# A change to a kernel

A Trainium2 kernel in raw Bass. Each change is traced through the code before it is run; then its result is given, and at the end why.

## The inputs

From the reference program:

~~~python
D_MODEL = 2048
BATCH = 1
SEQ = 256
DEPTH = 1
MEM_LEN = 256
ROPE_THETA = 500000.0
EPS = 1e-6
Q_BLOCK = 128
NEG = -1e30
NSA_HEADS = 16
NSA_KV_HEADS = 4
NSA_HPG = NSA_HEADS // NSA_KV_HEADS
NSA_DK = 96
NSA_DV = 64
NSA_ROT = NSA_DK // 4
CMP_BLOCK = 32
CMP_STRIDE = 16
SEL_BLOCK = 64
SEL_TOPK = 16
WINDOW = 512
MLA_HEADS = 16
MLA_NOPE = 64
MLA_ROPE = 32
MLA_DV = 64
MLA_Q_RANK = 512
MLA_KV_RANK = 256
XA_HEADS = 4
XA_DIM = 128
D_FF = 4 * D_MODEL
SPLITS = (NSA_HEADS * NSA_DK,
          NSA_KV_HEADS * NSA_DK, NSA_KV_HEADS * NSA_DV,
          NSA_KV_HEADS * NSA_DK, NSA_KV_HEADS * NSA_DV,
          NSA_KV_HEADS * NSA_DK, NSA_KV_HEADS * NSA_DV,
          NSA_HEADS * 3,
          MLA_Q_RANK, MLA_KV_RANK, MLA_ROPE,
          D_MODEL, D_MODEL)
D_IN = (NSA_HEADS * NSA_DK + 3 * NSA_KV_HEADS * (NSA_DK + NSA_DV) + NSA_HEADS * 3
        + MLA_Q_RANK + MLA_KV_RANK + MLA_ROPE + 2 * D_MODEL)
PLE_DIM = 256
HEAD_DIM = 128
ATTN_HEADS = 8
def setup_inputs(seed=0):
    out = dict(first_inputs(seed))
    for name, value in second_inputs(seed + 1).items():
        if name != "x":
            out[name + "_2"] = value
    return out
def setup_inputs(seed=0):
    import zlib
    import numpy as np
    out = dict(_drawn_inputs(seed))
    spreads = {}
    factors = {'g_mix': 7.244,
     'cmp_pos_k': 8.0,
     'cmp_pos_v': 8.0,
     'mla_g_q': 8.0,
     'mla_g_kv': 8.0,
     'g_xattn': 8.0,
     'g_mem': 8.0,
     'g_mlp': 2.667,
     'q_norm_2': 8.0,
     'k_norm_2': 8.0,
     'g_ret_2': 3.051,
     'g_ple_2': 22.522,
     'b_ple_gate_2': 200.0}
    for name, (base, spread) in spreads.items():
        noise = np.random.default_rng([zlib.crc32(name.encode()), seed]).standard_normal(out[name].shape)
        drawn = base * np.exp(spread * noise) if base else spread * noise
        out[name] = __import__('jax').numpy.asarray(drawn.astype(out[name].dtype))
    for name, factor in factors.items():
        out[name] = (out[name] * factor).astype(out[name].dtype)
    return out
~~~

## The kernel

This version passes the check below. Parts that the changes do not touch are left out, as marked.

~~~python
from contextlib import ExitStack
from dataclasses import dataclass
import numpy as np
import concourse.bass as bass
from concourse import mybir
F32 = mybir.dt.float32
F32R = mybir.dt.float32r
BF16 = mybir.dt.bfloat16
ALU = mybir.AluOpType
ACT = mybir.ActivationFunctionType
AX = mybir.AxisListType
ds = bass.ds
P = 128
# ... lines 14 to 17 left out
COLS = 512
# ... lines 19 to 68 left out
GAIN_AT = {g: KT * n for n, g in enumerate(GAINS)}
# ... lines 70 to 89 left out
    for name, (at, n) in CONST.items():
# ... lines 91 to 102 left out
    for name, (at, n) in CONST2.items():
        two[:, at:at + n] = np.asarray(parts[name], f32).reshape(P, n)
    return one, two
class Walk:
    def __init__(self):
        self.n = dict(group=0, chunk=0, turn=0, link=0, used=0, double=0, built=0, plain=0, ff=0, gud=0)
# ... lines 109 to 113 left out
def plan_items():
    items = []
    def add(kind, **what):
        n = sum(x["kind"] == kind for x in items)
        p = sum(x["kind"] == "attn" for x in items)
        u = sum(x["kind"] in ("attn", "cmp") for x in items)
        items.append(dict(kind=kind, n=n, p=p, u=u, **what))
# ... lines 121 to 125 left out
        kind, g = groups[i]
        return [("q", kind, g, i % 2), ("k", kind, g, i % 2)]
    for what, kind, g, slot in preps(0):
        last = add("prep", what=what, fam=kind, g=g, slot=slot)
    for i, (kind, g) in enumerate(groups):
        nxt, need = preps(i + 1), last + 1
        if nxt:
            what, k2, g2, s2 = nxt.pop(0)
            last = add("prep", what=what, fam=k2, g=g2, slot=s2)
        if kind == "nsa":
            todo = [(pair, br) for br in (1, 2) for pair in (0, 1)]
        else:
            todo = [(pair, 0) for pair in (0, 1)]
        for j, (pair, br) in enumerate(todo):
            if kind == "nsa" and j == 2:
                add("cmp", g=g, slot=i % 2)
            add("attn", fam=kind, g=g, slot=i % 2, pair=pair, br=br, need=need)
            if nxt and j == 0:
# ... lines 144 to 150 stand in the diff
    return [sum(NTILE[k] for k in plan[:n]) for n in range(len(plan) + 1)]
def step_item(plan):
    return [n + plan[:n].count("S") for n in range(len(plan) + 1)]
def item_kinds():
    kinds, loads, ring, mark = [], [], [], {}
    def plain(n, slots=(0, 1)):
        kinds.extend("W" * n)
        loads.extend([1] * n)
        ring.extend([slots] * n)
    def double(plan, slots, dmas=1):
        for step in plan:
            kinds.extend("BT" if step == "S" else "W")
            loads.extend([dmas, 0] if step == "S" else [dmas])
            ring.extend([slots] * (2 if step == "S" else 1))
    plain(119)
    mark["ff"] = len(kinds)
    for n in range(FF_BLOCKS):
        for _ in range(2):
            double(FF1_PLAN, (0, 1, 2))
        mark["ff1_end"] = len(kinds)
        for _ in range(2):
            double(FF2_PLAN, (0, 1, 2))
    mark["in2"] = len(kinds)
    plain(14 * 4 + 4 * 4)
# ... lines 175 to 183 stand in the diff
SUMS_BEFORE = [KINDS[:g].count("T") for g in range(len(KINDS) + 1)]
ITEM_OF = [g for g in range(len(KINDS)) if KINDS[g] != "T"]
SLOTS = 5
SUM_ITEM = [g for g in range(len(KINDS)) if KINDS[g] == "T"]
GUD_SUMS = SUMS_BEFORE[MARK["gud"]]
def load_of(g):
    return g - SUMS_BEFORE[g] - (KINDS[g] == "T")
def load_slots():
    slot, before, landed, held, turn = [], [], [], {}, 0
    for n, g in enumerate(ITEM_OF):
        turn = 0 if n == 0 or RING[g] != RING[ITEM_OF[n - 1]] else turn + 1
        at = RING[g][turn % len(RING[g])]
# ... lines 196 to 203 left out
class Tiles:
# ... lines 205 to 210 left out
    def part(self, pairs):
        return slice(self.at(pairs[0]), self.at(pairs[-1] + 1))
# ... lines 213 to 217 left out
def score_cols(it, t):
    if it["fam"] == "nsa" and it["br"] == 1:
        return ((16, 16 + P), (32 + P, 32 + 3 * P))[t]
    bs = [b for b, (tq, _) in enumerate(BLOCKS[it["fam"]]) if tq == t]
    return bs[0] * P, (bs[-1] + 1) * P
def build(nc, a, out):
# ... lines 224 to 226 left out
    with ctx:
        base = -(-nc.sbuf_base // 64) * 64
        KB = 1024
        def sb(name, shape, dtype, at):
            assert at % 4 == 0
            return nc.alloc_sbuf_tensor_at(name, shape, dtype, offset=base + at)
# ... lines 233 to 236 left out
        A_AT, B_AT, H_AT, W_AT = 64 * KB, 96 * KB, 128 * KB, 144 * KB
        ahi = sb("ahi", [P, KT, SEQ], F32R, A_AT)
        alo = sb("alo", [P, KT, SEQ], F32R, A_AT + 16 * KB)
        bhi = sb("bhi", [P, KT, SEQ], F32R, B_AT)
        blo = sb("blo", [P, KT, SEQ], F32R, B_AT + 16 * KB)
        h = sb("h", [P, TT, D], F32, H_AT)
        qkv = sb("qkv", [P, TT, QKV], F32, W_AT)
        P_AT = W_AT + 34464
        prob = sb("prob", [P, 2, 2, CAUSAL], F32, P_AT)
        probT = sb("probT", [P, 2, 2, CAUSAL], F32, P_AT + 6 * KB)
        prob3 = sb("prob3", [P, 2, CAUSAL], F32, B_AT + 5 * KB)
        probT3 = sb("probT3", [P, 2, CAUSAL], F32, B_AT + 28 * KB)
# ... lines 249 to 256 left out
        kcat = sb("kcat", [P, TT, HEADS, DK], F32, B_AT + 16 * KB)
        vm = sb("vm", [P, TT, HEADS * DV], F32, B_AT + 8 * KB)
        bdv = sb("bdv", [P, KVH, HPG * DV], F32, B_AT)
        w1k = sb("w1k", [DK, CB, DK], F32, B_AT)
        vST = sb("vST", [2 * DV, 2, KVH * SEQ // CS, CS // 2], F32, B_AT + 12 * KB)
        k1T = sb("k1T", [DK, KVH, SEQ], F32, B_AT + 20 * KB)
        k2T = sb("k2T", [DK, KVH, SEQ], F32, B_AT + 24 * KB)
# ... lines 264 to 268 left out
        mixed = sb("mixed", [P, TT, D], F32, W_AT)
        mhi = sb("mhi", [P, KT, SEQ], F32R, W_AT + 16 * KB)
        mlo = sb("mlo", [P, KT, SEQ], F32R, W_AT + 32 * KB)
        sga = sb("sga", [P, TT, COLS], F32, W_AT + 48 * KB)
        sgb = sb("sgb", [P, TT, COLS], F32, W_AT + 52 * KB)
        memt = sb("memt", [P, TT, D], F32, W_AT)
        kvx = sb("kvx", [P, TT, 2 * XW], F32, W_AT + 16 * KB)
        qx = sb("qx", [P, TT, XW], F32, W_AT + 24 * KB)
        qTx = sb("qTx", [P, 1, 4 * SEQ], F32, W_AT + 28 * KB)
        kTx = sb("kTx", [P, 1, 4 * SEQ], F32, W_AT + 32 * KB)
        probx = sb("probx", [P, 2, 2, COLS], F32, W_AT + 36 * KB)
        probTx = sb("probTx", [P, 2, 2, COLS], F32, W_AT + 44 * KB)
        ox = sb("ox", [P, TT, XW], F32, W_AT + 52 * KB)
        ohi = sb("ohi", [P, GKT, SEQ], F32R, W_AT + 24 * KB)
        olo = sb("olo", [P, GKT, SEQ], F32R, W_AT + 28 * KB)
        def tiles(name, plan, hi_at, lo_at):
            shape = [P, tile_at(plan)[-1], P]
            return Tiles(plan, sb(name + "_hi", shape, F32R, hi_at), sb(name + "_lo", shape, F32R, lo_at),
                         sb(name + "_f", shape, F32, lo_at))
        tile_bytes = lambda plan: tile_at(plan)[-1] * P * 4
# ... lines 289 to 295 stand in the diff
        gud_e = [sb("gud_e0", [P, TT, COLS], F32, W_AT), sb("gud_e1", [P, TT, COLS], F32, W_AT + 4 * KB)]
        raws = [raw[:, 0, :], raw[:, 1, :], sb("raw2", [P, GSIZE], F32, E_AT + 4 * KB)[:, :]]
        raws += [sb(f"raw{n}", [P, GSIZE], F32, W_AT + 41 * KB + 512 + 8 * KB * (n - 3))[:, :] for n in (3, 4)]
        raw_of = lambda n: raws[SLOT[n]]
        gfin = sb("gfin", [P, D], F32, B_AT)
        z = sb("z", [P, TT, 6 * W2], F32, W_AT)
        rg = sb("rg", [P, TT, W2], F32, B_AT)
        con2 = sb("con2", [P, NCONST2], F32, B_AT + 8 * KB)
        tmp2 = sb("tmp2", [P, TT, W2], F32, B_AT + 22 * KB)
        qkg = sb("qkg", [P, 2, D2], F32, B_AT + 30 * KB)
        mqk = sb("mqk", [P, 2, 2 * SEQ], F32, B_AT)
        mprob = sb("mprob", [P, 2, CAUSAL], F32, B_AT + 4 * KB)
        rqk = sb("rqk", [P, 2, 2 * SEQ], F32, W_AT + 48 * KB)
        pT2 = sb("pT2", [P, 2, CAUSAL], F32, W_AT + 52 * KB)
        xhi = sb("xhi", [P, GKT, SEQ], F32R, W_AT + 48 * KB)
        xlo = sb("xlo", [P, GKT, SEQ], F32R, W_AT + 52 * KB)
        pin = sb("pin", [P, TT, PLE], F32, W_AT + 42 * KB)
        bple = sb("bple", [P, D], F32, W_AT + 48 * KB)
        pr = sb("pr", [P, TT, D], F32, W_AT + 16 * KB)
        gt = [sb(f"gt{n}", [P, TT, COLS], F32, W_AT + 32 * KB + 4 * KB * n) for n in range(2)]
        gu = [sb(f"gu{n}", [P, TT, COLS], F32, W_AT + 40 * KB + 4 * KB * n) for n in range(2)]
# ... lines 317 to 339 left out
        rtmp2 = nc.alloc_sbuf_tensor_at("rtmp2", [P, 4, HEADS * ROPE // 2], F32, offset=base + B_AT + 28 * KB)
        pc_s = sc("pc_s", [TT, HPG, NC])
        pc = nc.alloc_sbuf_tensor_at("pc", [P, TT, HPG, 32], F32, offset=base + B_AT + 4 * KB)
        pcT = nc.alloc_sbuf_tensor_at("pcT", [P, TT, P], F32, offset=base + B_AT + 31 * KB)
# ... lines 344 to 358 left out
        def sem(name):
            return ctx.enter_context(nc.semaphore(name))
        x_in = [sem(f"x_in{n}") for n in range(4)]
        first_in = [sem(f"first_in{k}") for k in range(GKT - 1)]
        warm, first_turn, first_whi, first_wlo, first_ahi, first_lo = map(sem, ("warm", "first_turn", "first_whi", "first_wlo", "first_ahi", "first_lo"))
        half_done, half_logit, half_sig, half_ready = map(sem, (
            "half_done", "half_logit", "half_sig", "half_ready"))
        const_in, gmix_in, gains_in, cmpw_in, h_in, mem_in = map(sem, (
            "const_in", "gmix_in", "gains_in", "cmpw_in", "h_in", "mem_in"))
        gfin_in, con2_in, ple_in, out_done, setup = map(sem, (
            "gfin_in", "con2_in", "ple_in", "out_done", "setup"))
        raw_in = [sem(f"raw_in{s}") for s in range(SLOTS)]
        w_hi, w_lo, mm_done = sem("w_hi"), sem("w_lo"), sem("mm_done")
        acc_free = [sem(f"acc_free{s}") for s in range(2)]
        turn_ready, turn_hi, turned = sem("turn_ready"), sem("turn_hi"), sem("turned")
        small_ready = sem("small_ready")
        ssq_done, var_ready, rstd_ready = sem("ssq_done"), sem("var_ready"), sem("rstd_ready")
        h_ready = sem("h_ready")
        ff_hid, relu_done, h2_ready = sem("ff_hid"), sem("relu_done"), sem("h2_ready")
        a_link, v_link = sem("a_link"), sem("v_link")
        cmp_t, cmp_pos, cmp_h, cmp_in, cmp_th, cmp_g, cmp_o, cmp_end = map(sem, (
            "cmp_t", "cmp_pos", "cmp_h", "cmp_in", "cmp_th", "cmp_g", "cmp_o", "cmp_end"))
        mla_ready, gsig_ready = sem("mla_ready"), sem("gsig_ready")
        front, prep_done, exp_done = sem("front"), sem("prep_done"), sem("exp_done")
        cmp_mask, cmp_sub, cmp_exp = sem("cmp_mask"), sem("cmp_sub"), sem("cmp_exp")
        cmp_p, cmp_pt, cmp_pts, cmp_pv, cmp_done = map(sem, (
            "cmp_p", "cmp_pt", "cmp_pts", "cmp_pv", "cmp_done"))
        max_done, pt_done, pv_done, o_done = map(sem, ("max_done", "pt_done", "pv_done", "o_done"))
        pts_done, ptv_done = sem("pts_done"), sem("ptv_done")
        scaled, o_hi, o_lo = sem("scaled"), sem("o_hi"), sem("o_lo")
        mo_scaled, mo_hi, mo_lo = sem("mo_scaled"), sem("mo_hi"), sem("mo_lo")
        qk_var, qk_rstd, qk_ready, r_var, r_rstd, r_ready = map(sem, (
            "qk_var", "qk_rstd", "qk_ready", "r_var", "r_rstd", "r_ready"))
        gate_sig, out_ready, z_rstd = sem("gate_sig"), sem("out_ready"), sem("z_rstd")
        fill_free, gate_b0 = sem("fill_free"), sem("gate_b0")
        mm_half, w_hi_half = sem("mm_half"), sem("w_hi_half")
        pre_in, pre_sum = sem("pre_in"), sem("pre_sum")
        t_sum, t_hi, f_in, f_sum = sem("t_sum"), sem("t_hi"), sem("f_in"), sem("f_sum")
        bank_done, s1_out, q_free, silu_done, gud_hid = map(sem, (
            "bank_done", "s1_out", "q_free", "silu_done", "gud_hid"))
        xa_front, xa_prep, xa_max, xa_exp, xa_pt, xa_pts, xa_ptv, xa_v, xa_pv, xa_o = map(sem, (
            "xa_front", "xa_prep", "xa_max", "xa_exp", "xa_pt", "xa_pts", "xa_ptv", "xa_v", "xa_pv", "xa_o"))
        mo_turn, mo_heads, mo_front, mo_max, mo_exp, mo_pt, mo_pts, mo_ptv, mo_pv, mo_o = map(sem, (
            "mo_turn", "mo_heads", "mo_front", "mo_max", "mo_exp", "mo_pt", "mo_pts", "mo_ptv", "mo_pv", "mo_o"))
        re_turn, re_heads, re_front, re_dec, re_pv, re_o = map(sem, (
            "re_turn", "re_heads", "re_front", "re_dec", "re_pv", "re_o"))
        def ktiles(w):
            return w.rearrange("(kt p) n -> p kt n", p=P)
        win, win2 = ktiles(a["w_in"]), ktiles(a["w_in_2"])
# ... lines 408 to 428 left out
        def fill_plan():
# ... lines 430 to 434 left out
            assert sum(plan.values()) == FILL_UNITS
# ... lines 436 to 454 left out
        def fronts(m):
            return sum(it["kind"] != "cmp" for it in items[:m + 1])
# ... lines 457 to 467 left out
        def col(n):
            return slice(n * COLS, (n + 1) * COLS)
        LAST = ((0, col(3)), (1, slice(3 * COLS, 3 * COLS + COLS // 2)),
                (1, slice(3 * COLS + COLS // 2, 4 * COLS)))
# ... lines 472 to 477 left out
        BUILD = ({2: "in", 3: "sum", 4: "rest"}, {4: "in", 5: "sum rest"}, {5: "in sum", 6: "rest"},
                 {7: "in sum", 8: "rest"})
        def build_hooks(pairs, what):
# ... lines 481 to 484 left out
            for n, p in enumerate(pairs):
# ... lines 486 to 493 left out
        def _(sp):
            w = Walk()
            def room(n):
                if BEFORE[n] is not None:
# ... lines 498 to 500 left out
                    else:
                        sp.wait_ge(w_lo, g + 1)
# ... lines 503 to 511 left out
            def load_pair(src1, src2, c, step):
                n = w.n["group"]
                room(n)
                into = raw_of(n).rearrange("p (k f n) -> p k f n", k=2, f=2)
                for f, src in enumerate((src1, src2)):
                    ks = 1 if f and GUD_PLAN[step] == "S" else 2
                    sp.dma_start(into[:, 0:ks, f, :], src[:, 2 * step:2 * step + ks, c:c + COLS]
# ... lines 519 to 548 left out
            for c in range(3):
                group(ktiles(a["mla_w_uq"]), c * COLS, 0)
            for name in ("mla_w_uk", "mla_w_uv"):
                group(ktiles(a[name]), 0, 0, 2, 2 * COLS)
            wna, wml = ktiles(a["w_o_nsa"]), ktiles(a["w_o_mla"])
# ... lines 554 to 565 left out
            w.loop(2, first=1, body=lambda i: [chunks(ktiles(a["w_out"]), i * 2 * COLS + (j - 2) * COLS, 0) for j in range(2)])
            chunks(ktiles(a["xa_wkv"]), 0, 0)
            chunks(ktiles(a["xa_wq"]), 0, 0)
            for half in range(2):
                for kt in range(0, KT, FILL_KT):
                    group(ktiles(a["xa_wkv"]), XW + half * FILL_COLS, kt, FILL_KT, FILL_COLS)
            for c in range(4):
                group(ktiles(a["xa_wo"]), c * COLS, 0)
            f1, f2 = ktiles(a["w_ff1"]), a["w_ff2"]
            def ff(b):
                for c in range(2):
                    at = (b - 1) * 4 * COLS + c * 2 * COLS
                    for step in range(KT // 2):
                        wide(f1[:, 2 * step:2 * step + 2, at:at + 2 * COLS])
                for c in range(2):
                    for step in range(KT // 2):
                        at = ((b - 1) * KT + 2 * step) * P
# ... lines 583 to 587 left out
            w.loop(2, first=1, body=lambda i: [chunks(ktiles(a["w_o_2"]), i * 2 * COLS + (j - 2) * COLS, 0) for j in range(2)])
            wg, wu, wd = ktiles(a["w_gate_2"]), ktiles(a["w_up_2"]), a["w_down_2"]
            def gud(b, pairs=4):
                for c in range(pairs):
                    for step in range(len(GUD_PLAN)):
                        load_pair(wg, wu, b * 4 * COLS + (c - 4) * COLS, step)
                for c in range(4):
                    for k in range(0, 4 * pairs, GKT):
# ... lines 596 to 600 left out
            for c in range(2):
                group(ktiles(a["w_ple_proj_2"]), c * 2 * COLS, 0, 2, 2 * COLS)
            w.loop(2, first=1, body=lambda i: [chunks(ktiles(a["w_ple_gate_2"]), i * 2 * COLS + (j - 2) * COLS, 0)
# ... lines 604 to 607 left out
            for n, (t, c) in enumerate(LAST):
# ... lines 609 to 612 left out
        def _(pool):
            with nc.allow_non_contiguous_dma(reason="small rows"):
                pool.wait_ge(mm_done, 2)
                for n, g in list(enumerate(GAINS))[1:]:
# ... lines 617 to 631 left out
                pool.dma_start(memt[:, :, :], tok(a["mem"])).then_inc(mem_in, 16)
                pool.wait_ge(mm_done, MARK["ff1_end"])
                pool.dma_start(gfin[:, :], a["g_final"].rearrange("(a n) -> a n", a=1).to_broadcast([P, D])
                               ).then_inc(gfin_in, 16)
                pool.wait_ge(mm_done, MARK["in2"] + 5)
                pool.dma_start(con2[:, :], a["const2"]).then_inc(con2_in, 16)
                for n, g in enumerate(("q_norm_2", "k_norm_2")):
# ... lines 639 to 659 stand in the diff
                               ).then_inc(ple_in, 16)
                pool.dma_start(pin[:, :, :], tok(a["p_2"])).then_inc(ple_in, 16)
        @block.tensor
        def _(pe):
            w = Walk()
            def turn(srcs, wait=None, into=None):
                if wait:
# ... lines 667 to 669 left out
                for n, src in enumerate(srcs):
                    last = nc.tensor.transpose((into or tb[w.n["turn"] % 2])[:, n * P:(n + 1) * P], src, ident)
                last.then_inc(turn_ready, 1)
                w.n["turn"] += 1
                w.n["plain"] = w.n["turn"]
            def pieces(src, c0, n=GKT):
                return [src[:, t, c0 + k * P:c0 + (k + 1) * P] for k in range(n) for t in range(TT)]
            def products(c, n0, cols, hi, lo, kts, slot, goff, gcols, first, last, between=None):
                tiles = [(k, kt, t) for k, kt in enumerate(kts) for t in range(TT)]
                out_ = lambda t: acc[c % 2][:, t * COLS:t * COLS + cols]
                tt = lambda t: slice(t * P, (t + 1) * P)
                wc = lambda k: slice(k * gcols + goff, k * gcols + goff + cols)
# ... lines 682 to 694 left out
            def chunk(hi, lo, kts=KT, kt0=0, cols=COLS, hook=None, need=(), groups=None, head=None):
# ... lines 696 to 699 left out
                for j in range(groups):
# ... lines 701 to 705 left out
                    products(w.n["chunk"], 0, cols, *(head if head and j == 0 else (hi, lo)),
                             [kt0 + j * gk + k for k in range(gk)], w.n["group"] % SPLIT, 0, cols, j == 0, j == groups - 1,
                             between=lambda: pe.wait_ge(w_lo, w.val("group", 1))).then_inc(mm_done, 1)
# ... lines 709 to 711 left out
            def two_chunks(hi, lo, kt0, need=True):
# ... lines 713 to 715 left out
                for half in range(2):
                    fresh()
                    products(w.n["chunk"], 0, COLS, hi, lo, [kt0, kt0 + 1], w.n["group"] % SPLIT,
                             half * COLS, 2 * COLS, True, True,
                             between=lambda: pe.wait_ge(w_lo, w.val("group", 1))).then_inc(mm_done if half else mm_half, 1)
# ... lines 721 to 739 left out
            for k in range(GKT):
# ... lines 741 to 746 left out
                else:
                    pe.wait_ge(w_lo, 1)
# ... lines 749 to 751 left out
            for g in range(1, 8):
                j, c = divmod(g, 2)
                pe.wait_ge(turned, j + 1)
                pe.wait_ge(w_lo, g + 1)
# ... lines 756 to 769 left out
            def cmp_turn():
                pe.wait_ge(cmp_in, 1)
                pe.wait_ge(small_ready, 5)
                for s, (o, d) in enumerate(((O_KC, DK), (O_VC, DV))):
# ... lines 774 to 845 left out
            def unit(u, g0, into, act_hi, act_lo):
                g, kt, k = g0 + u // FILL_KT, u % KT, u % FILL_KT
                assert g == w.n["group"]
                if k == 0:
                    pe.wait_ge(w_lo, g + 1)
                wc = slice(k * FILL_COLS, (k + 1) * FILL_COLS)
                for t in range(TT):
                    o = into[:, t * FILL_COLS:(t + 1) * FILL_COLS]
# ... lines 854 to 862 left out
            def masks(o, at, step):
                off = 0 if at + 2 * step <= 2 * COLS else step - P
                both = o[:, at - off:at - off + 2 * step].rearrange("p (t k) -> p t k", t=TT)
# ... lines 866 to 1042 left out
            def x_turn_out(pair):
                turn(pieces(ox, 2 * pair * P, 2), lambda: pe.wait_ge(xa_o, pair + 1),
                     into=tb[1][:, pair * COLS:(pair + 1) * COLS])
# ... lines 1046 to 1063 left out
            pe.wait_ge(w_lo, w.val("group", 1))
# ... lines 1065 to 1072 left out
            def turn_tiles(n, c):
                if w.n["built"]:
                    pe.wait_ge(f_in, w.n["built"])
                plain = w.n["plain"]
# ... lines 1077 to 1082 left out
            def half_turn(srcs, *waits, build=False):
# ... lines 1084 to 1086 left out
                pe.wait_ge(turned, w.n["plain"])
# ... lines 1088 to 1100 left out
            def double_chunk(t, hooks={}, need={0: 0}):
# ... lines 1102 to 1105 left out
                def bank_free(n):
# ... lines 1107 to 1110 left out
                    else:
                        if d:
                            pe.wait_ge(q_free, 2 * d + n - 3)
                        if n == 2:
                            pe.wait_ge(f_in, w.n["built"])
                            pe.wait_ge(turned, w.n["plain"])
                def direct(at, slot, begin, end):
                    parts = ((b2, at, 0), (q3, at + 4, 1), (q4, at + 2, 0), (q5, at + 2, 1))
                    if begin:
                        pe.wait_ge(w_lo, w.val("group", 1))
                    if begin or end:
                        for n, (o, tile, half) in enumerate(parts):
                            if begin:
                                bank_free(n)
                            for k in range(2):
                                with_hi(o, t, tile + k, slot, 2 * k + half, begin and k == 0)
                                if end and n == 0 and k == 0:
                                    pe.wait_ge(w_lo, w.val("group", 1))
# ... lines 1129 to 1131 left out
                    else:
# ... lines 1133 to 1135 left out
                        pe.wait_ge(w_lo, w.val("group", 1))
# ... lines 1137 to 1141 left out
                def scheme(parts, slot):
# ... lines 1143 to 1145 left out
                    pe.wait_ge(w_lo, w.val("group", 1))
# ... lines 1147 to 1150 left out
                for n, kind in enumerate(t.plan):
# ... lines 1152 to 1160 left out
                    start, stop = n == t.plan.index("S"), n == t.plan.rindex("S")
# ... lines 1162 to 1168 left out
                w.n["double"] += 1
# ... lines 1170 to 1175 left out
            def ff(i, first=False, last=False):
# ... lines 1177 to 1179 left out
                double_chunk(ff1_t, {step: lambda n=n: turn_ff(n) for n, step in enumerate(TURN_STEP)}, {})
                w.n["ff"] += 1
                double_chunk(ff2_t, {step: lambda n=n: turn_ff(n) for n, step in enumerate(TURN_STEP)},
                             {0: 0, 4: 2, 5: 2, 6: 1, 7: 0})
                double_chunk(ff2_t, {step: lambda n=n: turn_fin(n) for n, step in enumerate(FIN_STEP)} if last else {}, {})
# ... lines 1185 to 1187 left out
            def banks_free():
                pe.wait_ge(q_free, 2 * w.n["double"])
                pe.wait_ge(s1_out, w.n["double"])
                pe.wait_ge(f_in, w.n["built"])
                pe.wait_ge(turned, w.n["plain"])
            c = w.n["chunk"]
            for n, (half, j) in enumerate(SIDE):
# ... lines 1195 to 1205 left out
                products(c + half, 0, COLS, ahi, alo, range(4 * j, 4 * j + 4), w.n["group"] % SPLIT, 0, COLS,
                         j == 0, j == 3, between=lambda: pe.wait_ge(w_lo, w.val("group", 1))).then_inc(mm_done, 1)
# ... lines 1208 to 1216 left out
            def pair_values(c, pair, by):
                for n in range(2):
                    for t in range(TT):
                        bs = [b for b, (tq, _) in enumerate(BLOCKS2) if tq == t]
# ... lines 1221 to 1315 left out
            def gud(pairs=4, first=False, last=False):
                for n in range(pairs):
# ... lines 1318 to 1323 left out
                kts = 4 * pairs
                chunk(ahi, alo, kts, hook=last_up, need=(0, pairs - 1))
# ... lines 1326 to 1341 left out
            for j in range(4):
                pe.wait_ge(w_lo, w.val("group", 1))
# ... lines 1344 to 1347 left out
                else:
                    for t in range(TT):
                        o, tt = acc[c % 2][:, t * COLS:(t + 1) * COLS], slice(t * P, (t + 1) * P)
# ... lines 1351 to 1359 left out
        def squares_before_end(r):
            return sum(TT * NSSQ.get(n, 4) for n in NORMS[:NORMS.index(r) + 1])
        @block.scalar
        def _(act):
# ... lines 1364 to 1376 left out
                        act.wait_ge(mm_done, g + 1 - SPLIT)
                    n_ = 3 * COLS if KINDS[g] == "B" else elements(g)
                    nc.scalar.activation(whi[:, g % SPLIT, 0:n_], raw_of(n)[:, 0:n_], ACT.Copy).then_inc(w_hi, 1)
            def sums_hi(g):
                m = SUMS_BEFORE[g] - GUD_SUMS
                for n in range(2):
                    part = slice(2 * n * COLS, 2 * (n + 1) * COLS)
                    src = tsum[:, g % SPLIT, part]
# ... lines 1385 to 1391 stand in the diff
            def block_of(n, hook=None, ev=None, early=False):
                def out():
                    act.wait_ge(mm_done, w.val("used", n))
                    ev()
                hooks = hook if isinstance(hook, dict) else {n // 2: hook} if hook else {}
                for j in range(n + 1):
                    if j in hooks:
# ... lines 1399 to 1520 left out
            def conv_half(half):
                g, part = w.n["group"], slice(half * GSIZE // 2, (half + 1) * GSIZE // 2)
# ... lines 1523 to 1551 left out
            def front_of(m):
# ... lines 1553 to 1572 left out
                elif it["kind"] == "attn":
                    act.wait_ge(max_done, it["n"] + 1)
                    p = it["p"]
                    for n in range(2):
                        for t in range(TT):
                            bs = [b for b, (tq, _) in enumerate(BLOCKS[f]) if tq == t]
# ... lines 1579 to 1674 left out
            def tiles_in(t, pairs, src, g=None):
                act.wait_ge(turn_ready, w.val("turn", 1))
                for n, p in enumerate(pairs):
                    into = t.f[:, t.at(p):t.at(p) + 4, :].rearrange("p (t k) i -> p k t i", t=TT)
                    of = src[:, 2 * n * SEQ:2 * (n + 1) * SEQ].rearrange("p (k t i) -> p k t i", k=2, t=TT)
                    if g is None:
                        last = nc.scalar.activation(into, of, ACT.Copy)
                        continue
                    for k in range(2):
                        last = nc.scalar.activation(into[:, k, :, :], of[:, k, :, :], ACT.Copy,
# ... lines 1685 to 1687 left out
            def tiles_hi(t, pairs):
                w.n["built"] += 1
                act.wait_ge(f_sum, w.n["built"])
                nc.scalar.activation(t.hi[:, t.part(pairs), :], t.f[:, t.part(pairs), :], ACT.Copy
# ... lines 1692 to 1695 left out
            def double_chunk(t, hooks, e1):
                items = step_item(t.plan)
                def first_sum():
                    act.wait_ge(mm_done, w.val("used", items[t.plan.rindex("S")] + 2))
# ... lines 1700 to 1702 left out
                w.n["double"] += 1
# ... lines 1704 to 1725 left out
            def relu_squares():
                c, d = w.n["chunk"] - 2, w.n["double"] - 1
                act.wait_ge(rstd_ready, NORMS.index(R_MLP) + 1)
                act.wait_ge(acc_free[c % 2], c // 2 + 1)
                for n, e in enumerate(ff_e):
# ... lines 1731 to 1751 left out
            def ff(i, first=False, last=False):
# ... lines 1753 to 1757 left out
                at = step_item(FF2_PLAN)
                double_chunk(ff2_t, {at[step]: lambda n=n: fin_half(n) for n, step in enumerate(FIN_STEP)} if last else {},
# ... lines 1760 to 1837 left out
            def silus():
                c, d = w.n["chunk"] - 2, w.n["double"] - 1
# ... lines 1840 to 1847 left out
            def gud(pairs=4, first=False, last=False):
                at = step_item(GUD_PLAN)
                for n in range(pairs):
# ... lines 1851 to 1859 left out
                block_of(pairs, lambda: turn(ahi, 4 * (pairs - 1)))
                for n in range(1, 4):
                    if n == 1 and last:
                        turn(ahi, 12, 2)
                    block_of(pairs, (lambda: ple_turn(n - 1)) if last else None)
# ... lines 1865 to 1869 left out
            for n in range(4):
                block_of(4, (lambda: (ple_turn(3), root(R_PLE))) if n == 0 else None)
                if n == 3:
                    for m, (t, c) in enumerate(LAST):
                        c = slice(c.start - 3 * COLS, c.stop - 3 * COLS)
# ... lines 1875 to 1880 left out
        def _(dve):
# ... lines 1882 to 1888 left out
            def conv(n):
                for _ in range(n):
# ... lines 1891 to 1896 left out
                        continue
                    dve.wait_ge(w_hi, g + 1)
                    n_ = 3 * COLS if KINDS[g] == "B" else elements(g)
                    V.tensor_tensor(wlo[:, g % SPLIT, 0:n_], raw_of(load_of(g))[:, 0:n_],
                                    whi[:, g % SPLIT, 0:n_].bitcast(F32), ALU.subtract).then_inc(w_lo, 1)
            def weight_sums(g):
                slot, r, n = g % SPLIT, raw_of(load_of(g)), SUMS_BEFORE[g]
# ... lines 1904 to 1910 stand in the diff
                    link(V.tensor_tensor(t[:, col(2)], pre[:, col(1)], r[:, col(1)], ALU.add))
                    linked()
                else:
                    dve.wait_ge(pre_sum, 32 * (m + 1))
                    V.tensor_tensor(t[:, col(2)], pre[:, col(1)], r[:, col(1)], ALU.add).then_inc(t_sum, 1)
                    dve.wait_ge(t_sum, 2 * n + 1)
                V.tensor_tensor(t[:, col(3)], t[:, col(2)], r[:, col(0)], ALU.add).then_inc(t_sum, 1)
                for k in range(2):
                    dve.wait_ge(w_hi if k else t_hi, g + 1 if k else n + 1)
                    part = slice(2 * k * COLS, 2 * (k + 1) * COLS)
                    last = V.tensor_tensor(wlo[:, slot, part], t[:, part] if k else pre,
                                           whi[:, slot, part].bitcast(F32), ALU.subtract)
                last.then_inc(w_lo, 1)
            def block_of(n, hook=None, ev=None, early=False):
# ... lines 1925 to 1953 left out
            def variance(r, size):
                dve.wait_ge(ssq_done, squares_before_end(r))
                n = NSSQ.get(r, 4)
                if n > 1:
                    link(V.tensor_reduce(var[:, r, :], ssq[:, r, :, 0:n], AX.X, ALU.add))
# ... lines 1959 to 1962 left out
                link(V.tensor_scalar(var[:, r, :], src, 1.0 / size, EPS, ALU.mult, ALU.add))
                linked()
                V.reciprocal(var[:, r, :], var[:, r, :]).then_inc(var_ready, 1)
            def add_h(n):
                def ev(s, done):
                    V.tensor_tensor(h[:, :, col(n)], v2(s[:, :]), h[:, :, col(n)], ALU.add).then_inc(done, 1)
                return ev
            def rope(x1, x2, c, s, tmp, by=None):
# ... lines 1971 to 1978 left out
                last = V.tensor_tensor(x2, t2, t3, ALU.add)
# ... lines 1980 to 1993 left out
            for k in range(GKT):
                end = k == GKT - 1
                dve.wait_ge(w_hi if end else first_whi, 1 if end else k + 1)
                V.tensor_tensor(wlo[:, 0, col(k)], raw[:, 0, col(k)], whi[:, 0, col(k)].bitcast(F32),
                                ALU.subtract).then_inc(w_lo if end else first_wlo, 1)
# ... lines 1999 to 2033 left out
            def with_pos(s):
                nblk = SEQ // CS
                dve.wait_ge(cmp_t, s + 1)
                if s:
                    for n in range(2):
                        for odd in range(2):
# ... lines 2040 to 2042 left out
                            V.tensor_tensor(vST[odd * DV:(odd + 1) * DV, n, :, :], src, pos_, ALU.add
# ... lines 2044 to 2046 left out
                for n, x in enumerate((k1T, k2T)):
                    pos_ = posT[0:DK, 0:1, n * CS:(n + 1) * CS].to_broadcast([DK, KVH * nblk, CS])
                    V.tensor_tensor(x[:, :, :].rearrange("p g (c j) -> p (g c) j", j=CS), src, pos_,
                                    ALU.add).then_inc(cmp_pos, 1)
# ... lines 2051 to 2104 left out
            def front_of(m):
                it = items[m]
                s = acc[bank(m)]
                if it["kind"] == "attn":
# ... lines 2109 to 2111 left out
                    for t in range(TT):
                        src = v2(s[:, :])[:, :, slice(*score_cols(it, t))]
                        if t and f == "nsa" and it["br"] == 1:
                            linked()
                            mine = slice(2 * it["pair"], 2 * it["pair"] + 2)
                            link(V.tensor_tensor(
                                pc_s[:, :, mine, :].rearrange("p t h c -> p h t c"),
                                v2(s[:, :])[:, :, 0:2 * (16 + P)].rearrange("p h (t c) -> p h t c", t=TT)[:, :, :, KC_AT:KS_AT],
                                b4, ALU.add))
# ... lines 2121 to 2132 left out
            def probs_of(m):
# ... lines 2134 to 2139 left out
                link(V.tensor_reduce(csum[:, 1, :], flat, AX.X, ALU.add))
# ... lines 2141 to 2192 left out
            def conv_half(half, n):
# ... lines 2194 to 2200 left out
                if half:
                    ins.then_inc(w_lo, 1)
# ... lines 2203 to 2220 left out
            def gates(i, last=False):
# ... lines 2222 to 2228 left out
                def second(s, done):
# ... lines 2230 to 2234 left out
                    V.tensor_tensor(out_(), out_(), sgb[:, :, :], ALU.add).then_inc(done, 1)
# ... lines 2236 to 2243 left out
            def first_second(s, done):
# ... lines 2245 to 2248 left out
                V.tensor_tensor(mixed[:, :, col(0)], mixed[:, :, col(0)], gb0, ALU.add).then_inc(done, 1)
# ... lines 2250 to 2315 left out
                return build_hooks(pairs, {"sum": lambda p: tiles_sum(t, (p,)), "rest": lambda p: tiles_lo(t, (p,))})
            def double_chunk(t, hooks, e):
# ... lines 2318 to 2322 left out
                def first_folds():
                    dve.wait_ge(s1_out, d + 1)
                    dve.wait_ge(bank_done, 3 * d + 1)
                    V.tensor_tensor(e0[:, :, :], v2(x[:, :]), both(e1[:, 0, :]), ALU.add).then_inc(free_x, 1)
                    dve.wait_ge(free_x, c // 2 + 1)
                    dve.wait_ge(bank_done, 3 * d + 2)
                    V.tensor_tensor(e1[:, :, :], v2(y[:, :]), both(e0[:, 1, :]), ALU.add).then_inc(free_y, 1)
# ... lines 2330 to 2334 left out
                V.tensor_tensor(e0[:, 1, :], tb[0][:, COLS:2 * COLS], e1[:, 1, :], ALU.add).then_inc(q_free, 1)
# ... lines 2336 to 2353 left out
            def add_ff(k):
                d = w.n["double"] - 1
                for n, e in enumerate(ff_e):
                    dve.wait_ge(q_free, 2 * d + 1 + n)
                    at = col(2 * k + n)
                    V.tensor_tensor(h[:, :, at], h[:, :, at], e[:, :, :], ALU.add).then_inc(h2_ready, 1)
# ... lines 2360 to 2545 left out
            def up_products():
                e0, e1 = gud_e
                dve.wait_ge(q_free, 2 * w.n["double"])
# ... lines 2549 to 2577 left out
            def finish(n):
# ... lines 2579 to 2581 left out
                V.tensor_tensor(h[:, :, col(n)], h[:, :, col(n)], gu[n % 2][:, :, :], ALU.add).then_inc(out_ready, 1)
# ... lines 2583 to 2595 left out
            def half_logits(m):
# ... lines 2597 to 2599 left out
                V.scalar_tensor_tensor(gt[1][:, t, at], s[:, t * COLS + at.start:t * COLS + at.stop],
                                       rstd[:, R_PLE, t:t + 1], bple[:, c], ALU.mult, ALU.add).then_inc(half_logit, 1)
            def half_finish(m):
# ... lines 2603 to 2607 left out
                V.tensor_tensor(h[:, t, c], h[:, t, c], gu[1][:, t, at], ALU.add).then_inc(half_ready, 1)
# ... lines 2609 to 2638 left out
~~~

## The check

Each version is built for the chip and then run in the instruction-level simulator with its race detector on. The run must end, and the outputs must be finite and agree with the reference within bounds. A version can fail by a data race, a semaphore race, a deadlock, NaN or inf, wrong values, a read of memory that it has not written, or a refusal by the build. The simulator fills memory that was never written with NaN and refuses most reads of bytes that still belong to an earlier tile.

## Change 1, to the kernel above

~~~diff
--- before.py
+++ after.py
@@ -144,7 +144,7 @@
                 what, k2, g2, s2 = nxt.pop(0)
                 last = add("prep", what=what, fam=k2, g=g2, slot=s2)
     return items, (range(0, len(items)),)
-FF1_PLAN, FF2_PLAN, GUD_PLAN = "DDSDDSDD", "DDSDDSDD", "DDSDSDSD"
+FF1_PLAN, FF2_PLAN, GUD_PLAN = "DDSDDSDD", "DDSDDSDD", "DDSSDSSD"
 FF_BLOCKS, GUD_PAIRS = 4, (4, 4, 3)
 NTILE = {"D": 6, "S": 7}
 def tile_at(plan):
@@ -175,9 +175,9 @@
     mark["gud"] = len(kinds)
     for n, pairs in enumerate(GUD_PAIRS):
         for _ in range(pairs):
-            double(GUD_PLAN, (0, 1, 3, 4), 2)
+            double(GUD_PLAN, (0, 1, 3), 2)
         mark["gud_end"] = len(kinds)
-        plain(4 * pairs, (0, 1) if n == len(GUD_PAIRS) - 1 else (0, 1, 3, 4))
+        plain(4 * pairs, (0, 1) if n == len(GUD_PAIRS) - 1 else (0, 1, 3))
     plain(18)
     return kinds, loads, ring, mark
 KINDS, LOADS, RING, MARK = item_kinds()
@@ -289,7 +289,8 @@
         ff1_t = tiles("ff1", FF1_PLAN, A_AT, A_AT + tile_bytes(FF1_PLAN))
         ff2_t = tiles("ff2", FF2_PLAN, W_AT, W_AT + tile_bytes(FF2_PLAN))
         gud_t = tiles("gud", GUD_PLAN, B_AT, W_AT + 12 * KB)
-        tpre = [sb("tpre0", [P, 2, COLS], F32, W_AT + 8 * KB), sb("tpre1", [P, 2, COLS], F32, B_AT + 27 * KB)]
+        tpre = [sb("tpre0", [P, 2, COLS], F32, W_AT + 8 * KB), sb("tpre1", [P, 2, COLS], F32, B_AT + 27 * KB),
+                sb("tpre2", [P, 2, COLS], F32, W_AT + 50 * KB)]
         E_AT = A_AT + 2 * tile_bytes(FF1_PLAN)
         ff_e = [sb("ff_e0", [P, TT, COLS], F32, E_AT),
                 sb("ff_e1", [P, TT, COLS], F32, W_AT + 2 * tile_bytes(FF2_PLAN))]
@@ -639,21 +640,24 @@
                     pool.dma_start(qkg[:, n, :], a[g].rearrange("(a n) -> a n", a=1).to_broadcast([P, D2])
                                    ).then_inc(con2_in, 16)
                 pool.wait_ge(mm_done, MARK["gud"] - 3)
-                wg, wu, n = ktiles(a["w_gate_2"]), ktiles(a["w_up_2"]), 0
-                for b, pairs in enumerate(GUD_PAIRS):
-                    for c in range(pairs):
-                        for step in [k for k in range(len(GUD_PLAN)) if GUD_PLAN[k] == "S"]:
-                            at = slice((4 * b + c) * COLS, (4 * b + c + 1) * COLS)
-                            into = tpre[n % 2]
-                            if n >= 2:
-                                pool.wait_ge(w_lo, SUM_ITEM[GUD_SUMS + n - 2] + 1)
-                            pool.dma_start(into[:, 0, :], wu[:, 2 * step, at]).then_inc(pre_in, 16)
-                            pool.dma_start(into[:, 1, :], wg[:, 2 * step + 1, at]).then_inc(pre_in, 16)
-                            pool.wait_ge(pre_in, 32 * (n + 1))
-                            for k in range(2):
-                                pool.dma_start(into[:, k, :], wu[:, 2 * step + 1, at], accum_op=ALU.add
-                                               ).then_inc(pre_sum, 16)
-                            n += 1
+                wg, wu = ktiles(a["w_gate_2"]), ktiles(a["w_up_2"])
+                steps = [(slice(c * COLS, (c + 1) * COLS), step) for c in range(sum(GUD_PAIRS))
+                         for step, kind in enumerate(GUD_PLAN) if kind == "S"]
+                def copied(n):
+                    at, step = steps[n]
+                    if n >= 3:
+                        pool.wait_ge(w_lo, SUM_ITEM[GUD_SUMS + n - 3] + 1)
+                    pool.dma_start(tpre[n % 3][:, 0, :], wu[:, 2 * step, at]).then_inc(pre_in, 16)
+                    pool.dma_start(tpre[n % 3][:, 1, :], wg[:, 2 * step + 1, at]).then_inc(pre_in, 16)
+                copied(0)
+                copied(1)
+                for n, (at, step) in enumerate(steps):
+                    pool.wait_ge(pre_in, 32 * (n + 1))
+                    for k in range(2):
+                        pool.dma_start(tpre[n % 3][:, k, :], wu[:, 2 * step + 1, at], accum_op=ALU.add
+                                       ).then_inc(pre_sum, 16)
+                    if n + 2 < len(steps):
+                        copied(n + 2)
                 pool.wait_ge(w_lo, MARK["gud_end"])
                 pool.wait_ge(mm_done, MARK["gud_end"])
                 pool.dma_start(bple[:, :], a["b_ple_gate_2"].rearrange("(a n) -> a n", a=1).to_broadcast([P, D])
@@ -1385,7 +1389,7 @@
                     if m >= 0 and n == 0:
                         act.wait_ge(mm_done, g + 1 - SPLIT)
                         act.wait_ge(pre_sum, 32 * (m + 1))
-                        src = tpre[m % 2][:, :, :].rearrange("p k n -> p (k n)")
+                        src = tpre[m % 3][:, :, :].rearrange("p k n -> p (k n)")
                     else:
                         act.wait_ge(t_sum, 2 * SUMS_BEFORE[g] + 1 + n)
                     nc.scalar.activation(whi[:, g % SPLIT, part], src, ACT.Copy).then_inc(w_hi if n else t_hi, 1)
@@ -1904,7 +1908,7 @@
                 t = tsum[:, slot, :]
                 dve.wait_ge(mm_done, g + 1 - SPLIT)
                 m = n - GUD_SUMS
-                pre = t[:, 0:2 * COLS] if m < 0 else tpre[m % 2][:, :, :].rearrange("p k n -> p (k n)")
+                pre = t[:, 0:2 * COLS] if m < 0 else tpre[m % 3][:, :, :].rearrange("p k n -> p (k n)")
                 if m < 0:
                     V.tensor_tensor(v2(pre), both(r[:, col(3)]), v2(r[:, COLS:3 * COLS]), ALU.add).then_inc(t_sum, 1)
                     dve.wait_ge(t_sum, 2 * n + 1)
~~~

### Trace

1. Hunks in order.
 - `GUD_PLAN` goes from "DDSDSDSD" to "DDSSDSSD". This touches kinds, tile counts and sum items.
 - The gud ring goes from (0,1,3,4) to (0,1,3), for both the double and the plain items.
 - `tpre` gains `tpre2` at W_AT+50 KB, 4 KiB per partition.
 - The Pool producer is rewritten. Copies run two ahead of the accumulates, with three buffers, `pre_in` and `pre_sum`.
 - Scalar and Vector readers index `tpre[m % 3]`.
 - `raw_of`, `load_pair` and the sum arithmetic are untouched.

2. Plan counts. The old plan has S at steps 2, 4, 6, so three; the new one has 2, 3, 5, 6, so four. Items per chunk go from 11 to 12. `step_item` becomes 0,1,2,4,6,7,9,11,12. Tiles become 4·6+4·7 = 52, from 51. Sums become 11·4 = 44, from 33. `SUM_ITEM`, `MARK`, `SUMS_BEFORE` and the load list all derive from the plan. The first S stays at step 2 and the last at step 6, so `t.plan.index("S")` and `rindex("S")` are unmoved. The plan still begins and ends with D, which the begin and end branches of `direct` use.

3. Does the larger tile set collide? 52·128·4 = 26624 bytes = 26 KiB. The hi part covers B_AT+0..26 KB, and `tpre1` starts at B_AT+27 KB. The lo and f parts cover W_AT+12..38 KB; `raw3` starts at W_AT+41.5 KB and `tpre0` ends at 12 KB. The extra 512 bytes lie in free gaps. `gt` at W_AT+32 KB belongs to the later gate phase. No overlap among these live tiles.

4. Where does `tpre2` lie? W_AT+50..54 KB. `raw3` covers 41.5..49.5 KB and `raw4` covers 49.5..57.5 KB. The overlap is with `raw4`, but slot 4 appears in no ring now: ff uses (0,1,2), gud uses (0,1,3), the others (0,1). `raws` still has five entries and `SLOTS` five semaphores, which is harmless. `ff_e1` is at W_AT+2·25 = 50 KB (FF2 tiles: 6·6+2·7 = 50), the same bytes, but its last use is in the ff phase.

5. Other aliases of 50..54 KB include `xhi` (48..52), `xlo` (52..56), `rqk`, `pT2` and `bple`. Could `copied(2)` overwrite `xhi` or `xlo` still being read? The producer starts after `pool.wait_ge(mm_done, MARK["gud"] - 3)`. With four groups in the last `w_o_2` chunk (`4 * 4` items), that count means the group j=0 at item gud-4 is complete. The matmul takes the special operand by `head if head and j == 0`, so a four-ktile head would be last read exactly there, and j=1..3 take the 16-ktile operand. The call that passes `xhi` is left out; the printed shape agrees with the threshold, and no printed line reads it later.

6. `bple` at 48..56 KB is loaded after `w_lo` and `mm_done` reach `MARK["gud_end"]`. All 44 sums are consumed by then, since each T item's `w_lo` increment follows the Vector reads of `pre`. Closed.

7. Producer run, first trips.
 - `copied(0)` writes `tpre0` and `copied(1)` writes `tpre1`, each two DMAs of +16.
 - n=0: wait `pre_in` ≥ 32, two accumulates into `tpre0`, then `copied(2)` into `tpre2` with no wait; it is that buffer's first use.
 - n=1: wait 64, accumulate into `tpre1`, then `copied(3)` waits for `w_lo` of sum 0 and writes `tpre0`.
 - Middle, n=20: wait 672, accumulate into `tpre[2]`, `copied(22)` waits for sum 19 and writes `tpre[1]`; 19 % 3 = 1, so it is the right buffer.
 - Last, n=43: wait 1408 = 32·44, no further copy, as 45 is out of range. The last copy is `copied(43)` at n=41.

8. Is the reuse wait strong enough? In the Vector sum, `dve.wait_ge(w_hi if k else t_hi, ...)` precedes the subtractions, and only `last` increments `w_lo`. `t_hi` is raised by the Scalar read of `tpre[m % 3]`, so that read precedes `w_lo`. The Vector k=0 read of `pre` precedes the increment in queue order, and the Vector engine is strict FIFO. Write after read is ordered.

9. Can the producer deadlock? Accumulate n+1 stands behind `copied(n+2)`, which needs sum n-1. Sum n-1 needs accumulate n-1, issued two trips earlier. Adjacent S items (B T B T) need sums 0 and 1 in succession: accumulate 1 is behind only `copied(2)`, which does not wait. Later, accumulate n+1 needs sum n-1 only, which comes earlier in the item order. No cycle.

10. Can different increments meet `pre_in` ≥ 32? Copies 0 and 1 are both outstanding, four +16 sources on one semaphore. The Trainium skill says two DMAs in flight on a shared semaphore can satisfy an earlier count early, and that one queue does not order completions. On silicon this is a hazard: accumulate 0 might touch `tpre0` before its copy has landed. Before the change, copies n+1 were issued only after the wait for copies n, so this overlap is new.

11. Does the checker model that? The earlier producer gives a test. Accumulates n=0 raise `pre_sum` to 32; n=1 issues copies, waits only for `pre_in` ≥ 64, and issues accumulates raising `pre_sum` with no wait for the first pair. The consumer's `pre_sum` ≥ 32 thus had four outstanding sources, all DMAs of the Pool queue, in a version that passed. This is evidence that the detector credits same-queue Pool DMAs in issue order; it does not prove it. With that order, 32·(n+1) on `pre_in` means copy n exactly, because only copies raise it and they are issued in n order. The hazard stays open as the main risk.

12. Values. `steps` uses flat c in 0..10, and the old `4 * b + c` over pairs 4, 4, 3 gives the same columns. S loads keep gate both rows and up row 0 (`ks = 1`); Pool supplies up(2s)+up(2s+1) and gate(2s+1)+up(2s+1), as before. Readers use m % 3 with m = SUMS_BEFORE - GUD_SUMS, matching the producer's n. The Vector `t_sum` counts and `2 * SUMS_BEFORE[g] + 1 + n` are derived.

13. Three raw slots: an S load is held until its T item. Loads proceed in item order and conversions in the same order, so at most two consecutive S loads are held, each released by its own sum. The slot-switch guard in `load_slots` is partly left out, but it computes from `RING`. The Scalar and Vector hooks keyed by step go through `step_item`; the hooks for gud are partly left out.

14. Weighing: addresses, buffer rotation, counts and order close on printed lines. The riskiest new access is the accumulate after a shared `pre_in` count; `pool.wait_ge(pre_in, 32 * (n + 1))` closes it only with in-order credit on the Pool queue, which the prior `pre_sum` use suggests. A pass is the likelier forecast, with a semaphore race as the alternative.

Verdict before the run: it passes the check (chance of passing: 64 in 100).

### Result

The version failed with a semaphore race.

~~~text
SemaphoreRace: Pool (I-1241) waits for semaphore $197 pre_in >= 32, which can be met by Pool (I-1236) (incremented it to 16), Pool (I-1237) (incremented it to 32) and also by Pool (I-1238) (incremented it to 48), Pool (I-1239) (incremented it to 64): on hardware the wait may pass after either.
~~~

## Trying a fix

Step 10 found it: `copied(0)` (I-1236, I-1237) and `copied(1)` (I-1238, I-1239) share `pre_in`, so I-1241's 32 is ambiguous. `pre_sum` likewise loses its order, since copy n+1 now precedes accumulate n. Semaphores per buffer separate both and keep the lookahead.

~~~diff
--- before.py
+++ after.py
@@ -394,5 +394,6 @@
         fill_free, gate_b0 = sem("fill_free"), sem("gate_b0")
         mm_half, w_hi_half = sem("mm_half"), sem("w_hi_half")
-        pre_in, pre_sum = sem("pre_in"), sem("pre_sum")
+        pre_in = [sem(f"pre_in{s}") for s in range(3)]
+        pre_sum = [sem(f"pre_sum{s}") for s in range(3)]
         t_sum, t_hi, f_in, f_sum = sem("t_sum"), sem("t_hi"), sem("f_in"), sem("f_sum")
         bank_done, s1_out, q_free, silu_done, gud_hid = map(sem, (
@@ -648,13 +649,13 @@
                     if n >= 3:
                         pool.wait_ge(w_lo, SUM_ITEM[GUD_SUMS + n - 3] + 1)
-                    pool.dma_start(tpre[n % 3][:, 0, :], wu[:, 2 * step, at]).then_inc(pre_in, 16)
-                    pool.dma_start(tpre[n % 3][:, 1, :], wg[:, 2 * step + 1, at]).then_inc(pre_in, 16)
+                    pool.dma_start(tpre[n % 3][:, 0, :], wu[:, 2 * step, at]).then_inc(pre_in[n % 3], 16)
+                    pool.dma_start(tpre[n % 3][:, 1, :], wg[:, 2 * step + 1, at]).then_inc(pre_in[n % 3], 16)
                 copied(0)
                 copied(1)
                 for n, (at, step) in enumerate(steps):
-                    pool.wait_ge(pre_in, 32 * (n + 1))
+                    pool.wait_ge(pre_in[n % 3], 32 * (n // 3 + 1))
                     for k in range(2):
                         pool.dma_start(tpre[n % 3][:, k, :], wu[:, 2 * step + 1, at], accum_op=ALU.add
-                                       ).then_inc(pre_sum, 16)
+                                       ).then_inc(pre_sum[n % 3], 16)
                     if n + 2 < len(steps):
                         copied(n + 2)
@@ -1389,5 +1390,5 @@
                     if m >= 0 and n == 0:
                         act.wait_ge(mm_done, g + 1 - SPLIT)
-                        act.wait_ge(pre_sum, 32 * (m + 1))
+                        act.wait_ge(pre_sum[m % 3], 32 * (m // 3 + 1))
                         src = tpre[m % 3][:, :, :].rearrange("p k n -> p (k n)")
                     else:
@@ -1916,5 +1917,5 @@
                     linked()
                 else:
-                    dve.wait_ge(pre_sum, 32 * (m + 1))
+                    dve.wait_ge(pre_sum[m % 3], 32 * (m // 3 + 1))
                     V.tensor_tensor(t[:, col(2)], pre[:, col(1)], r[:, col(1)], ALU.add).then_inc(t_sum, 1)
                     dve.wait_ge(t_sum, 2 * n + 1)
~~~

Copy n+3 is issued after Pool waited for copy n, and only after `w_lo` of sum n, which follows both readers' `pre_sum` waits. Each count therefore has one set of sources. Four more semaphores are needed; from `pre_in` at $197, the printed names leave room below 256. The remaining risk is a hidden fault in the adjacent S steps, the left-out hooks or the bytes of `tpre2`. A pass remains likelier. Chance of passing: 70 in 100.

The patched version passed the check.

The run confirms that splitting `pre_in` and `pre_sum` by buffer passes the check; the patched version was not run on a chip. The patch cures the fault: each wait now counts only its own buffer's DMAs. It gives up neither the third buffer nor the lookahead, and costs four more semaphores. The `pre_sum` hunks were not run alone, so the run does not prove that they were needed.

## Why change 1 failed

The rule that decides the case is in the Trainium skill's page on DMA bandwidth and descriptors: one semaphore per in-flight slot, because the engines finish independently. An increment outside a count is safe only when it is ordered after the wait, or after the increments that the wait counted.

Before the change, the copies for n+1 were issued after the `pre_in` wait for n. Accumulate n+1 was issued after a wait for copies that stood behind accumulate n. The strongly ordered semaphore writes of those copies account for the order on `pre_sum`. The lookahead removes both orders.

In the patched version the next copies into a buffer are issued after Pool's wait for the previous ones. They also follow `w_lo` of the sum that read the buffer, and so both readers' `pre_sum` waits.

A chip could be harmed too: an accumulate could start before its copy landed, and the same page says that a plain write landing inside an accumulate is lost.

The trace in hindsight. Step 10 found the fault and saw that the change introduced the overlap. Step 11 then argued it away: from the passing kernel's shared `pre_sum` it inferred that the checker credits Pool DMAs in issue order, and step 14 rested the pass on "in-order credit on the Pool queue". The message refutes that inference for `pre_in`. The skill's warning, which step 10 had cited, also says that one queue does not order completions.

The comparison overlooked an order in the old producer. There the second pair of accumulates came only after new copies, issued behind the first pair, and after a wait for `pre_in` at 64. The copies at the head of the new producer have no such wait between them. Under the rule for increments that a wait did not count, this explains why the old `pre_sum` could pass, though no run isolates it.

The trace used `pre_sum` as evidence and did not ask whether the change removed its protection. The recounted figures of 52 tiles, 44 sums and 1408 hold.

To carry over. When a change issues the next buffer's DMAs before waiting for the previous buffer's, check that each in-flight buffer has its own semaphore, or that the increments outside each count are ordered after the wait or after the increments that it counts. Check the semaphores further down the chain too. A shared count is not made safe by one issuing queue, nor by another shared semaphore that happened to pass: look for the wait that ordered that one.
